# A change to a kernel

A Trainium2 kernel in raw Bass. Each change is traced through the code before it is run; then its result is given, and at the end why.

## The inputs

From the reference program:

~~~python
D_MODEL = 1024
BATCH = 1
SEQ = 256
DEPTH = 2
N_META = 16
BLOCK = 128
PAD = BLOCK - N_META
MLA_HEADS = 8
MLA_NOPE = 64
MLA_ROPE = 32
MLA_QK = MLA_NOPE + MLA_ROPE
MLA_V = 64
Q_LORA = 384
KV_LORA = 256
ROPE_BASE = 10000.0
FOX_HEADS = 8
FOX_DIM = 64
CONV_WIDTH = 3
D_FF = 4 * D_MODEL
EPS = 1e-6
NEG = -1e30
N_EVEN = (DEPTH + 1) // 2
N_ODD = DEPTH // 2
ATTN_SPLITS = (Q_LORA, KV_LORA, MLA_ROPE, FOX_HEADS * FOX_DIM, FOX_HEADS * FOX_DIM, FOX_HEADS * FOX_DIM, FOX_HEADS)
ATTN_IN = Q_LORA + KV_LORA + MLA_ROPE + 3 * FOX_HEADS * FOX_DIM + FOX_HEADS
MIX_OUT = MLA_HEADS * MLA_V + FOX_HEADS * FOX_DIM
N_MIXERS = 2
N_ATTN_LAYERS = (DEPTH + 1) // 2
N_MLSTM_LAYERS = DEPTH // 2
DA_HEADS = 8
DA_HEAD_DIM = 64
DA_V_DIM = 2 * DA_HEAD_DIM
DA_PROJ = 3 * DA_HEADS * 2 * DA_HEAD_DIM
Q_BLOCK = 128
REL_BUCKETS = 32
REL_MAX_DIST = 128
ML_HEADS = 4
ML_V_DIM = D_MODEL // ML_HEADS
ML_QK_DIM = ML_V_DIM // 2
ML_CHUNK = 64
CONV_WIDTH_2 = 4
D_FF_2 = 4 * D_MODEL
def setup_inputs(seed=0):
    out = dict(first_inputs(seed))
    for name, value in second_inputs(seed + 1).items():
        if name != "x":
            out[name + "_2"] = value
    return out
def setup_inputs(seed=0):
    import zlib
    import numpy as np
    out = dict(_drawn_inputs(seed))
    spreads = {}
    factors = {'g_mix': 3.331,
     'g_mlp': 3.057,
     'g_cq': 8.0,
     'g_ckv': 8.0,
     'g_q_mla': 8.0,
     'g_k_mla': 8.0,
     'g_q_fox': 8.0,
     'g_k_fox': 8.0,
     'b_forget': 64.0,
     'attn_lambda_q1_2': 200.0,
     'attn_lambda_k1_2': 3.395,
     'attn_lambda_q2_2': 23.208,
     'mlstm_norm_2': 13.216,
     'mlstm_b_i_2': 200.0,
     'mlstm_conv_b_2': 200.0,
     'mlstm_head_norm_2': 128.321,
     'rel_bias_2': 4.664,
     'attn_norm_2': 8.0,
     'attn_lambda_k2_2': 8.0,
     'attn_subln_2': 8.0,
     'mlp_norm_2': 8.0,
     'mlstm_conv_w_2': 4.613}
    for name, (base, spread) in spreads.items():
        noise = np.random.default_rng([zlib.crc32(name.encode()), seed]).standard_normal(out[name].shape)
        drawn = base * np.exp(spread * noise) if base else spread * noise
        out[name] = __import__('jax').numpy.asarray(drawn.astype(out[name].dtype))
    for name, factor in factors.items():
        out[name] = (out[name] * factor).astype(out[name].dtype)
    return out
~~~

## The kernel

This version passes the check below. Parts that the changes do not touch are left out, as marked.

~~~python
from contextlib import ExitStack
import concourse.bass as bass
from concourse import mybir
F32 = mybir.dt.float32
F32R = mybir.dt.float32r
ALU = mybir.AluOpType
ACT = mybir.ActivationFunctionType
P = 128
D = 1024
KB = D // P
N_META, SEQ = 16, 256
T = N_META + SEQ
HALO = N_META - 2
# ... lines 14 to 21 left out
HEADS = 8
# ... lines 23 to 25 left out
FOX = 64
# ... lines 27 to 29 left out
S = SEQ
# ... lines 31 to 37 left out
RING = 4
PSR = 4
# ... lines 40 to 70 left out
def plan():
# ... lines 72 to 84 left out
    add("a_of", "half", KB // 2, 2)
    add("a_om", "half", KB // 2, 2)
# ... lines 87 to 92 left out
    add("d_in", "std", 16, 2)
    add("d_v", "tok", 8, 2)
    add("d_out", "std", KB, 2)
# ... lines 96 to 116 left out
def build(nc, d, out):
    blocks, base = plan()
    n_blocks = len(blocks)
    B = {k: v[0] for k, v in base.items()}
# ... lines 121 to 124 left out
    counts = [("a_in", 19), ("a_uk", 16), ("a_of", 8), ("a_om", 8), ("up0", 32), ("dn0", 8), ("c_in", 24),
              ("c_out", 8), ("up1", 32), ("dn1", 8), ("d_in", 24), ("d_out", 8), ("up2", 32), ("dn2", 8),
# ... lines 127 to 133 left out
    FULL, HALOED, LAST = (0, T), (HALO, T - HALO), (N_META, S)
# ... lines 135 to 137 left out
    MLP = [HALOED, LAST, LAST, LAST]
    UPW = [d["w_mlp_up"][0], d["w_mlp_up"][1], d["mlp_w1_2"][0], d["mlp_w1_2"][1]]
    DNW = [d["w_mlp_down"][0], d["w_mlp_down"][1], d["mlp_w2_2"][0], d["mlp_w2_2"][1]]
    with ExitStack() as ctx:
# ... lines 142 to 147 left out
        PS = ctx.enter_context(nc.psum_tensor("PS", [P, 8, 512], F32))
# ... lines 149 to 228 left out
        w_hi, w_lo, w_used, psum_read = Z["w_hi"], Z["w_lo"], Z["w_used"], Z["psum_read"]
# ... lines 230 to 232 left out
        def raw_view(b):
# ... lines 234 to 241 left out
            if kind == "half":
# ... lines 243 to 248 left out
        def part_view(buf, b):
# ... lines 250 to 257 left out
            if kind in ("half", "tok"):
# ... lines 259 to 262 left out
        def half_view(view, half):
            n = view.shape[1] // 2
            return view[:, half * n:half * n + n]
# ... lines 266 to 278 left out
            return buf[:, i * S + m * w:i * S + (m + 1) * w]
        def d_tile_t(n, k=None):
            i = n % TS
            base = (n // TS * 3 + i) * P
            return d_pT[:, base:base + P * (i + 1)] if k is None else d_pT[:, base + k * P:base + (k + 1) * P]
        def d_score_bank(n):
            return 7 if n < 12 and n % 2 else 5
        def zb(buf, n):
            return buf[:, bass.ds(n * S, S)]
        def gain(n, k):
            which, col = GAIN[n]
            return (vec_a if which == "a" else vec_b)[:, bass.ds(k + col, 1)]
        def va(name, k=0, lo=0, hi=P):
            return vec_a[lo:hi, row_a[name] + k:row_a[name] + k + 1]
        def vb(name, k=0, lo=0, hi=P):
            return vec_b[lo:hi, row_b[name] + k:row_b[name] + k + 1]
        def f32(ap):
            return ap.bitcast(F32)
        def kpn(w):
# ... lines 298 to 304 stand in the diff
                return o + 2
            return (o + 1) % PSR if o < A_LEAD or o >= O["a_om"] else (o + 1) % 2
        def x_bank(k):
            return (k + 1) % 8
        N_A = 2 * HEADS * NT
        N_D = HEADS * TS
        M_BLOCKS = 3 * KB + 1
        M_TAIL = 3
        WARM = 24
        M_GATE = 4
        M_LAST = 22
        M_Z = (0, 1, 4, 5, None, 16, 17, 2, 3, 6, 7, 18, 19, 8, 9, 20, 21, 10, 11, 22, 23, 12, 13, 14, 15)
        QK_AT = (0, 2, 3, 1, 7, 9, 8, 10)
        QK_POOL = (2, 4, 7)
        QK_DVE = (0, 1, 3, 5, 6)
        CONV_AT = (0, 2, 8, 12, 14)
        QK_LOG = (2, 4, 8, 10, 13, 14, 16, 17)
        O_AT = (13, 14, 17, 18, 21)
        V_LAST = (6, 12, 16, 20)
        ROW_AT = (10, 13, 16, 19)
        S_AT = (11, 14, 17, 20)
        D_AT = (13, 16, 19, 22)
# ... lines 327 to 330 left out
        A_LEAD = 13
# ... lines 332 to 337 left out
        USED = {2 * j - 25: j for j in range(13, 19)} | {14 + 2 * u: 19 + u for u in range(HEADS)} | {32 + 4 * u: 27 + u for u in range(4)}
# ... lines 339 to 342 left out
        D_V_AT = (17, 19, 21, 23)
# ... lines 344 to 346 left out
        D_STEPS = 3 * KB
        D_T_BANK = 3
# ... lines 349 to 365 left out
        def o_bank(c, a):
            return (O["up3"] + FB - 4 + 2 * c + a + 1) % PSR
# ... lines 368 to 374 left out
        def _(sp):
# ... lines 376 to 401 left out
            half = HEADS * FOX // 2
# ... lines 403 to 405 left out
            linear("a_rest", wa, [fv, fq + half, fk + half, fv + half, 4 * P, 2 * P, 0])
# ... lines 407 to 409 left out
            for stage, rows in (("a_of", slice(KB // 2, KB)), ("a_om", slice(0, KB // 2))):
# ... lines 411 to 416 left out
            linear("d_in", d["attn_w_in_2"][0], [third * D + 2 * P * p for third, p in D_COLS])
            linear("d_out", d["attn_w_out_2"][0], range(0, D, 2 * P))
# ... lines 419 to 432 left out
        def _(act):
            A = nc.scalar.activation
            def split_hi(b, i=0, per=8):
                if b >= n_blocks:
                    return
                g = blocks[b][1]
                act.wait_ge(raw_ready[g % RAW], i * (16 * (per // 2 // RAW)) + 16 * (g // RAW + 1))
                if b >= RING:
                    act.wait_ge(w_used, i * per + (b - RING + 1))
                A(part_view(whi, b), raw_view(b), ACT.Copy).then_inc(w_hi, 1)
            def split_hi_half(b, half):
                if half == 0:
# ... lines 445 to 447 left out
                ins = A(half_view(part_view(whi, b), half), half_view(raw_view(b), half), ACT.Copy)
                if half:
# ... lines 450 to 461 left out
            def square(n, k, tok):
                act.wait_ge(Z["acc_ready"], 9 * n + k)
                A(sq[:, k % 2, 0:tok[1]], at(h, k, tok), ACT.Square).then_inc(Z["sq_ready"], 1)
# ... lines 465 to 475 left out
            def out_proj(stage, n, tok):
                for j in range(KB):
                    if j < KB - 1:
                        split_hi(B[stage] + j + RING)
                    residual(n, j, tok, (psum_read, O[stage] + j + 1))
                split_hi(B[stage] + KB - 1 + RING)
            def mlp(m, tok):
                up, dn, c0 = f"up{m}", f"dn{m}", FB * m
                def up_blocks(i):
                    for j in range(8):
                        if m:
                            split_hi(B[up] + j + RING + (8 * i if isinstance(i, int) else 0), 0 if isinstance(i, int) else i, 8)
# ... lines 488 to 491 left out
                        else:
# ... lines 493 to 496 left out
                            split_hi(B[up] + j + RING + (8 * i if isinstance(i, int) else 0), 0 if isinstance(i, int) else i, 8)
# ... lines 498 to 503 left out
                if m == 3:
                    for j in range(FB):
                        split_hi(B[dn] + j + RING)
# ... lines 507 to 510 left out
                with act.Fori(0, 2) as i:
                    for j in range(16):
                        if j < 15:
                            split_hi(B[dn] + j + RING, i, 16)
# ... lines 515 to 517 left out
                    split_hi(B[dn] + 15 + RING, i, 16)
# ... lines 519 to 543 left out
            split_hi(0)
            split_hi(1)
            for k in range(KB // 2, KB):
                x_high(k)
            split_hi(2)
            for k in range(KB // 2):
                x_square(k)
            split_hi(3)
            for k in range(KB // 2, KB):
                x_square(k)
            for b in (4, 5):
                split_hi(b)
# ... lines 556 to 596 left out
            for j in range(A_LEAD):
# ... lines 598 to 602 left out
                if j >= 2:
                    split_hi(B["a_in"] + j + RING)
# ... lines 605 to 618 left out
            for n in range(-1, N_A + 3):
# ... lines 620 to 632 left out
                for half in range(2):
                    if n - 1 - half in USED:
                        split_hi_half(USED[n - 1 - half] + RING, half)
                j = 12 + n // 2
                if 2 <= n <= 12 and n % 2 == 0:
                    act.wait_ge(psum_read, j + 1)
                    if j in LATENT:
                        c = LATENT[j]
                        g = va("g_cq", c) if c < CQB else va("g_ckv", c - CQB)
                        A(at(ch, c, FULL), a_z(z_in(j))[:, 0:T], ACT.Copy, scale=g).then_inc(Z["c_hi"], 1)
                        act.wait_ge(Z["rel_out"], 16)
                        A(LATENT_SQ[c], a_z(z_in(j))[:, 0:T], ACT.Square).then_inc(Z["c_sq"], 1)
                    else:
                        A(kpe[NOPE:QK, 2, :], kpe[NOPE:QK, 0, :], ACT.Square).then_inc(Z["c_sq"], 1)
                if n == 10:
                    act.wait_ge(Z["c_row"], 2)
                    A(lnv[:, :], rstd2[:, :], ACT.Ln).then_inc(Z["c_ln"], 1)
                    act.wait_ge(Z["c_ln"], 1)
                    A(lnv[:, :], lnv[:, :], ACT.Exp, scale=-0.5).then_inc(Z["c_ln"], 1)
# ... lines 652 to 664 stand in the diff
            norm(2, HALOED)
            for j in range(3 * KB):
                f = j % KB
                split_hi(B["c_in"] + j + RING)
                if KB <= j < 2 * KB:
                    act.wait_ge(psum_read, O["c_in"] + j + 1)
                    A(cy[:, f, :], gg[:, f, 0:S], ACT.Copy, scale=va("conv_w", f)).then_inc(Z["cc_w0"], 1)
                if j >= 2 * KB:
                    act.wait_ge(Z["cs_ready"], f + 1)
                    A(at(yh, f, LAST), cs[:, f % 2, :], ACT.Copy).then_inc(Z["y_hi"], 1)
            out_proj("c_out", 3, LAST)
            mlp(1, LAST)
            act.wait_ge(w_used, B["d_in"])
            act.wait_ge(Z["rel_spread"], 16)
            act.dma_start(dbias[:, :, :], bass.AP(rel_many.tensor, P - 1, [[HEADS * 3 * P - 1, P], [3 * P, HEADS], [1, S]]))\
                .then_inc(Z["bias_in"], 16)
            norm(4, LAST)
            def d_exp(n):
                act.wait_ge(Z["d_max"], n + 1)
# ... lines 684 to 693 left out
            def d_prob_t(n):
                w = P * (n % TS + 1)
                act.wait_ge(Z["d_t"], n + 1)
                A(d_tile_t(n), PS[:, D_T_BANK, 0:w], ACT.Copy).then_inc(Z["d_pt"], 1)
# ... lines 698 to 707 left out
                act.wait_ge(Z["d_ln"], hd + 1)
                A(d_rs[:, hd % 2, :], d_rs[:, hd % 2, :], ACT.Exp, scale=-0.5).then_inc(Z["d_rs"], 1)
            def d_rstd_last():
                act.wait_ge(Z["d_ss"], HEADS - 1)
                act.wait_ge(Z["d_res"], HEADS - 2)
                A(d_rs[:, :, :], PS[:, MISC, :].rearrange("p (a s) -> p a s", a=2), ACT.Ln, bias=lam[:, 7:8], scale=1.0 / P)\
                    .then_inc(Z["d_ln"], 1)
                act.wait_ge(Z["d_ln"], HEADS - 1)
                A(d_rs[:, :, :], d_rs[:, :, :], ACT.Exp, scale=-0.5).then_inc(Z["d_rs"], 1)
            def d_y_hi(hd):
                act.wait_ge(Z["d_res"], hd + 1)
                A(at(yh, hd, LAST), d_o[:, hd % 2, :], ACT.Copy).then_inc(Z["y_hi"], 1)
            for s in range(D_STEPS):
                for n in tiles_at(D_S_AT, s - 4):
                    d_prob_t(n)
                for hd in tiles_at(D_H_AT, s - 1):
                    d_square(hd)
                for hd in tiles_at(D_H_AT, s - 2):
# ... lines 726 to 732 stand in the diff
                    which, hd = D_QK[z]
                    if which == "q":
                        A(zb(dqh, hd), d_z(z), ACT.Copy).then_inc(Z["d_hi"], 1)
                    else:
                        if hd >= D_KEYS:
# ... lines 738 to 743 stand in the diff
                    d_weigh(n)
            d_prob_t(15)
            d_square(5)
            d_rstd(4)
            d_y_hi(3)
            d_square(6)
# ... lines 750 to 757 stand in the diff
            out_proj("d_out", 5, LAST)
            mlp(2, LAST)
            norm(6, LAST)
            def log_sum(t, x, done, n):
                A(t, x, ACT.Abs).then_inc(done, 1)
                act.wait_ge(done, n + 1)
                A(t, t, ACT.Exp, scale=-1.0).then_inc(done, 1)
                act.wait_ge(done, n + 2)
                A(t, t, ACT.Ln, bias=1.0).then_inc(done, 1)
            def gate_exp(f):
                act.wait_ge(Z["ms_arg"], f + 1)
                A(zb(og, f), zb(og, f), ACT.Exp).then_inc(Z["ms_done"], 1)
            def gate_log(f, j):
                act.wait_ge(psum_read, m_reads(j))
                if f >= 2:
                    act.wait_ge(Z["ms_arg"], f - 1)
                log_sum(act_r[:, f % 2, 0:S], zb(og, f), Z["ms_log"], 3 * f)
            def m_y_hi(hd):
# ... lines 776 to 805 left out
            def m_rstd(hd):
                r = hd % 2
                act.wait_ge(Z["m_ss"], hd + 1)
                A(m_rs[:, r, :], PS[:, MISC, S:2 * S], ACT.Ln, bias=eps[:, 0:1], scale=1.0 / ML_V).then_inc(Z["m_ln"], 1)
                act.wait_ge(Z["m_ln"], hd + 1)
                A(m_rs[:, r, :], m_rs[:, r, :], ACT.Exp, scale=-0.5).then_inc(Z["m_rs"], 1)
# ... lines 812 to 826 left out
                A(zb(mqk, f), zb(mz, f), ACT.Identity, bias=vb("mlstm_conv_b_2", f), scale=vb("mlstm_conv_w_2", 3 * KB + f))\
                    .then_inc(Z["mq_first"], 1)
            for j in range(M_LAST):
                if j - 1 in V_LAST:
                    m_read_values(V_LAST.index(j - 1))
                if j == M_GATE + 4:
                    act.wait_ge(Z["mg_rows"], 1)
                    act.dma_start(row_dram, mgate[:, 7:10:2, :]).then_inc(Z["row_out"], 16)
                if j == M_GATE + 5:
                    act.wait_ge(Z["row_out"], 16)
                    act.dma_start(m_row[:, 0, :, :], bass.AP(row_dram.tensor, 0, [[0, P], [S, 2], [1, S]])).then_inc(Z["row_in"], 16)
                    act.dma_start(m_row[:, 1:, :, :], bass.AP(row_dram.tensor, 2 * S, [[0, P], [2 * S, ML_HEADS - 1], [S, 2], [1, S]]))\
                        .then_inc(Z["rows_in"], 16)
                if j - 1 in D_AT:
                    m_den_log(D_AT.index(j - 1))
                if j == M_GATE + 2:
                    act.wait_ge(psum_read, m_reads(M_GATE))
                    A(mgate[:, 2, :], mgate[:, 1, :], ACT.Abs, bias=vb("mlstm_b_f_2", 0, 0, ML_HEADS)).then_inc(Z["mg_ln"], 1)
                    act.wait_ge(Z["mg_ln"], 1)
# ... lines 846 to 855 stand in the diff
                if j - 1 in D_AT:
                    m_square(D_AT.index(j - 1))
                if j in CONV_AT:
                    conv_first(QK_DVE[CONV_AT.index(j)])
                if j - 2 in QK_LOG:
                    qk_exp(QK_LOG.index(j - 2))
                if j - 1 in G_AT:
                    m_y_hi(G_AT.index(j - 1))
                if j in QK_LOG:
                    qk_log(QK_LOG.index(j))
                if j - 1 in L_AT:
                    gate_exp(L_AT.index(j - 1))
                if j in L_AT:
                    gate_log(L_AT.index(j), O_AT[L_AT.index(j)])
            split_hi(B["m_in"] + 22 + RING)
            gate_exp(4)
            gate_log(5, 22)
            m_den_log(3)
            gate_exp(5)
            m_den_exp(3)
            m_square(3)
            split_hi(B["m_in"] + 23 + RING)
            m_y_hi(2)
            gate_log(6, 23)
            m_rstd(3)
# ... lines 881 to 883 left out
            split_hi(B["m_in"] + 24 + RING)
# ... lines 885 to 903 left out
        def _(dve):
# ... lines 905 to 926 left out
            def split_lo(b, i=0, per=8):
                if b >= n_blocks:
                    return
                dve.wait_ge(w_hi, i * per + (b + 1))
                V.tensor_tensor(part_view(wlo, b), raw_view(b), f32(part_view(whi, b)), ALU.subtract).then_inc(w_lo, 1)
            def split_lo_half(b, half):
                dve.wait_ge(w_hi, b + 1)
                ins = V.tensor_tensor(half_view(part_view(wlo, b), half), half_view(raw_view(b), half),
                                      f32(half_view(part_view(whi, b), half)), ALU.subtract)
                if half:
                    ins.then_inc(w_lo, 1)
            def low_part(n, k, tok, i=0):
                kk = i * 4 + k
                dve.wait_ge(Z["x_hi"], i * 4 + (8 * n + k + 1))
                stt(at(xl, kk, tok), at(h, kk, tok), gain(n, kk), f32(at(xh, kk, tok)), ALU.mult, ALU.subtract)\
                    .then_inc(Z["x_ready"], 1)
            def halves(o, bk):
                return V.tensor_reduce(o, PS[:, bk, :].rearrange("p (a t) -> p t a", a=2), mybir.AxisListType.X, ALU.add)
            def out_proj(stage, n, tok):
                for j in range(KB):
                    dve.wait_ge(w_used, B[stage] + j + 1)
                    if n == 1:
                        V.tensor_tensor(at(h, j, tok), PS[:, bank(stage, j), 0:tok[1]], at(h, j, tok), ALU.add).then_inc(psum_read, 1)
                    else:
                        b = bank(stage, j)
# ... lines 952 to 961 stand in the diff
                    def hid_low(j):
                        dve.wait_ge(Z["hid_hi"], i * 8 + (c0 + j + 1))
                        dve.wait_ge(Z["hid_sq"], i * 8 + (2 + c0 + j + 1))
                        V.tensor_tensor(hid(hl, i * 8 + j, tok[1]), act_s[:, j % 2, 0:tok[1]],
                                        f32(hid(hh, i * 8 + j, tok[1])), ALU.subtract).then_inc(Z["hid_ready"], 1)
                    for j in range(8):
                        if m:
                            dve.wait_ge(w_used, i * 8 + (B[up] + j + 1))
                            if m > 1 or j > 1:
                                dve.wait_ge(Z["relu_done"], i * 8 + (c0 - FB + j - 1))
                            halves(tmp[:, j % 2, 0:S], bank(up, j)).then_inc(psum_read, 1)
                            if j:
                                hid_low(j - 1)
                        split_lo(B[up] + j + RING + (8 * i if isinstance(i, int) else 0), 0 if isinstance(i, int) else i, 8)
                        if not m or j == 7:
                            hid_low(j)
                with dve.Fori(0, FB // 8 - (m == 3)) as i:
                    up_blocks(i)
# ... lines 980 to 982 left out
                if m == 3:
                    for j in range(FB):
                        split_lo(B[dn] + j + RING)
# ... lines 986 to 1004 left out
                with dve.Fori(0, 2) as i:
                    for j in range(16):
# ... lines 1007 to 1020 left out
                        if j % 8 < 6:
                            split_lo(B[dn] + j + RING, i, 16)
                        else:
                            low_part(2 * m + 2, o, tok, i)
                        if j % 8 == 7:
                            split_lo(B[dn] + j - 1 + RING, i, 16)
                            split_lo(B[dn] + j + RING, i, 16)
# ... lines 1028 to 1066 left out
            split_lo(0)
            x_copy(1)
            split_lo(1)
# ... lines 1070 to 1072 left out
            split_lo(2)
            for k in range(3, KB):
                x_copy(k)
            for b in (3, 4, 5):
                split_lo(b)
# ... lines 1078 to 1090 left out
            def fox_norm(u):
# ... lines 1092 to 1094 left out
                for e in range(2):
                    half = slice(FOX * e, FOX * e + FOX)
                    ins = stt((aq, ak)[k][0:FOX, 2 * a + e, :], z[half, 0:T], gqs[half, 2 * k:2 * k + 1], ars[half, u % 4, :],
# ... lines 1098 to 1146 left out
            for j in range(A_LEAD):
# ... lines 1148 to 1151 left out
                if 2 <= j < A_LEAD - 1:
                    split_lo(B["a_in"] + j + RING)
# ... lines 1154 to 1189 left out
            def add_out(stage, q, n_half):
                if q % 2:
                    dve.wait_ge(w_used, B[stage] + q // 2 + 1)
                else:
                    dve.wait_ge(Z["a_half"], n_half + q // 2 + 1)
                V.tensor_tensor(at(h, q, HALOED), PS[:, a_bank(O[stage] + q), 0:HALOED[1]], at(h, q, HALOED), ALU.add)\
                    .then_inc(psum_read, 1)
            swap = [(p + ROPE // 2) % ROPE for p in range(ROPE)]
            k0, k1 = kpe[NOPE:QK, 0, :], kpe[NOPE:QK, 1, :]
            sums = PS[:, MISC, 0:T]
            s_kv, r_kv, t = rstd2[NOPE:P, :], lnv[NOPE:P, :], gkv[NOPE:P, :]
            for n in range(-1, N_A + 3):
                v = n - 14
                if 2 <= n < 12 and n % 2 == 0:
                    a_read(12 + n // 2)
                if n == -1:
                    a_max(1)
                elif 0 < n < N_A - 1:
                    a_max(n + 1)
                if n == 12:
# ... lines 1210 to 1215 stand in the diff
                    mla_read(v)
                if n == 11:
                    dve.wait_ge(Z["c_ln"], 2)
                    step(mul(s_kv, s_kv, r_kv))
                    step(mul(t, s_kv, r_kv))
                if n == 13:
                    step(mul(t, t, r_kv))
                if n in (1, 2, 3):
                    fox_norm(4 + n)
                if n == 5:
                    step(V.tensor_scalar(k1, k0, va("g_k_mla", 0, NOPE, QK), None, ALU.mult))
                if n == 6:
                    step(V.stream_shuffle(kpe[QK:P, 1, :], k1, swap))
                    dve.wait_ge(Z["c_sum"], 1)
                    V.tensor_scalar(kpe[NOPE:NOPE + 1, 2, :], sums[NOPE:NOPE + 1, :], QK * EPS, None, ALU.add).then_inc(Z["c_row"], 1)
                if n == 7:
                    step(mul(k0, kpe[QK:P, 1, :], rope[QK:P, :]))
                if n == 8:
# ... lines 1234 to 1240 stand in the diff
                if n == 10:
                    dve.wait_ge(Z["c_sum"], 2)
                    step(V.tensor_scalar(rstd2[:, :], sums, 1.0 / KV_LORA, EPS, ALU.mult, ALU.add))
                    dve.wait_ge(Z["c_row"], 1)
                    both_rows = [x.unsqueeze(1).broadcast_to((1, 2, T)) for x in (kpe[NOPE:NOPE + 1, 2, :], rstd2[NOPE:NOPE + 1, :])]
                    mul(asq[NOPE:NOPE + 1, 2:4, :], *both_rows).then_inc(Z["c_row"], 1)
                if n == 13:
                    mul(k0, k1, rstd2[NOPE:QK, :])
                    step(mul(kpe[QK:P, 0, :], k1, rstd2[NOPE:QK, :]))
                if 0 <= n - 17 < N_MLA:
                    mla_norm(n - 17)
                if n >= NT and n % NT == 0:
                    a_scale(n // NT - 1)
                if n == 12:
                    step(V.tensor_scalar(t, t, -0.5, 1.5, ALU.mult, ALU.add))
                    mul(s_kv, s_kv, t)
                if 12 + n // 2 in LATENT and 2 <= n <= 12 and n % 2 == 0:
                    latent_low(12 + n // 2)
                if n >= 8 and (n - 8) % (2 * NT) == 0:
                    p = (n - 8) // (2 * NT)
                    bl = (p + 4) % 8
                    dve.wait_ge(Z["y_hi"], p + 1)
                    V.tensor_tensor(at(yl, bl, FULL), PS[:, SIDE, 0:T], f32(at(yh, bl, FULL)), ALU.subtract).then_inc(Z["y_ready"], 1)
# ... lines 1264 to 1270 stand in the diff
                add_out("a_om", q, n_half)
            low_part(1, 0, HALOED)
            low_part(1, 1, HALOED)
            split_lo(B["a_om"] + RING)
            add_out("a_om", 4, n_half)
            low_part(1, 2, HALOED)
            low_part(1, 3, HALOED)
            for q in (5, 6):
                add_out("a_om", q, n_half)
                low_part(1, q - 1, HALOED)
            split_lo(B["a_om"] + 1 + RING)
            add_out("a_om", 7, n_half)
            for q in (6, 7):
                low_part(1, q, HALOED)
            for b in (2, 3):
                split_lo(B["a_om"] + b + RING)
            mlp(0, HALOED)
            wide = HALOED[1]
            norm(2, HALOED, True)
            for j in range(3 * KB):
                f, bk = j % KB, bank("c_in", j)
                dve.wait_ge(w_used, B["c_in"] + j + 1)
                if j < KB:
                    mul(cg[:, f, :], PS[:, bk, 0:wide], rstd2[:, 0:wide]).then_inc(psum_read, 1)
                    split_lo(B["c_in"] + j + RING)
                elif j < 2 * KB:
# ... lines 1297 to 1299 left out
                    split_lo(B["c_in"] + j + RING)
# ... lines 1301 to 1303 left out
                else:
# ... lines 1305 to 1310 left out
                    split_lo(B["c_in"] + j + RING)
# ... lines 1312 to 1326 left out
            dve.wait_ge(w_used, B["d_in"])
# ... lines 1328 to 1354 left out
                    .then_inc(Z["d_res"], 1)
            def d_y_low(hd):
                dve.wait_ge(Z["y_hi"], 16 + hd + 1)
                V.tensor_tensor(at(yl, hd, LAST), d_o[:, hd % 2, :], f32(at(yh, hd, LAST)), ALU.subtract).then_inc(Z["y_ready"], 1)
            def d_read_values(p):
                dve.wait_ge(w_used, B["d_in"] + D_V_AT[p] + 1)
                if p == 0:
                    dve.wait_ge(Z["d_rtok"], 1)
                for a in range(TS):
                    V.tensor_scalar(dvt[:, a, p * 2 * P:(p + 1) * 2 * P], PS[:, bank("d_in", D_V_AT[p] - 1 + a), 0:S], d_rt[:, a:a + 1],
                                    None, ALU.mult).then_inc(psum_read, 1)
            def d_lows(z):
                which, hd = D_QK[z]
                if which == "q":
                    q = slice((hd - 1) * S, (hd + 1) * S)
                    V.tensor_tensor(dql[:, q].rearrange("p (f s) -> p f s", f=2), d_zs(z)[:, :, :],
                                    f32(dqh[:, q]).rearrange("p (f s) -> p f s", f=2), ALU.subtract).then_inc(Z["d_lo"], 2)
                else:
                    k = hd % D_KEYS
# ... lines 1374 to 1380 stand in the diff
                    d_prob(n)
                for n in tiles_at(D_S_AT, s - 1):
                    dve.wait_ge(Z["bias_in"], 16)
                    d_max(n)
                for n in tiles_at(D_S_AT, s - 2):
                    d_ratio(n)
                for hd in tiles_at(D_H_AT, s - 2):
                    d_scale(hd)
                for hd in tiles_at(D_H_AT, s - 3):
                    d_y_low(hd)
                for z in tiles_at(D_QK_AT, s):
                    if z >= 4:
                        dve.wait_ge(Z["d_lo"], z - 3)
                    dve.wait_ge(w_used, B["d_in"] + s + 1)
# ... lines 1395 to 1406 stand in the diff
            d_y_low(4)
            d_scale(6)
            d_y_low(5)
            d_scale(7)
            d_y_low(6)
            d_y_low(7)
            split_lo(B["d_in"] + D_STEPS - 1 + RING)
            out_proj("d_out", 5, LAST)
            mlp(2, LAST)
            norm(6, LAST)
            dve.wait_ge(w_used, B["m_in"])
            def m_args(hd):
                if hd == 0:
                    dve.wait_ge(Z["row_in"], 16)
                    dve.wait_ge(Z["m_causal"], 2)
                else:
                    dve.wait_ge(Z["rows_in"], 16)
                for j in range(TS):
                    stt(m_e[:, hd % 2, j, j * P:S], m_row[:, hd, 1, j * P:S], m_u[:, j, hd:hd + 1], m_cut[:, 0:S - j * P], ALU.add, ALU.min)\
# ... lines 1426 to 1488 left out
            def conv_rest(u):
# ... lines 1490 to 1494 left out
                for back in (1, 2, 3):
                    ins = stt(acc_f[:, back:], z_f[:, 0:S - back], vb("mlstm_conv_w_2", (3 - back) * KB + f), acc_f[:, back:],
                              ALU.mult, ALU.add)
                    if back < 3:
# ... lines 1499 to 1501 left out
            for j in range(M_LAST):
# ... lines 1503 to 1510 left out
                if j - 1 in D_AT:
                    m_divide(D_AT.index(j - 1))
                if j - 3 in D_AT:
                    m_scale(D_AT.index(j - 3))
# ... lines 1515 to 1525 left out
                split_lo(B["m_in"] + j + RING)
# ... lines 1527 to 1537 left out
            split_lo(B["m_in"] + 22 + RING)
# ... lines 1539 to 1542 left out
            split_lo(B["m_in"] + 23 + RING)
# ... lines 1544 to 1550 left out
            split_lo(B["m_in"] + 24 + RING)
# ... lines 1552 to 1569 left out
        def _(pool):
            Gp = nc.gpsimd
            def sums(n, count, loop=False):
# ... lines 1573 to 1575 left out
                def add(k, i=0):
                    if n in (3, 5, 7) and k < KB - 1:
                        pool.wait_ge(w_used, B[("c_out", "d_out", "m_out")[n // 2 - 1]] + k + 2)
# ... lines 1579 to 1628 left out
            sums(1, HALOED[1])
            squares(0, HALOED[1])
            sums(2, HALOED[1], True)
# ... lines 1632 to 1634 left out
            for m in (1, 2, 3):
# ... lines 1636 to 1639 left out
                if m == 1:
                    pool.wait_ge(w_used, B["d_in"])
# ... lines 1642 to 1646 left out
                if m == 2:
                    def conv_pool(u):
# ... lines 1649 to 1654 left out
                        for back in (1, 2, 3):
                            term = mt1[:, f * S:(f + 1) * S - back]
                            pool.wait_ge(Z["mq_odd_step"], 6 * u + 2 * back - 1)
                            Gp.tensor_scalar(term, z_f[:, 0:S - back], vb("mlstm_conv_w_2", (3 - back) * KB + f), None, ALU.mult)\
                                .then_inc(Z["mq_odd_step"], 1)
                            pool.wait_ge(Z["mq_odd_step"], 6 * u + 2 * back)
                            Gp.tensor_tensor(acc_f[:, back:], acc_f[:, back:], term, ALU.add)\
                                .then_inc(Z["mq_odd_step" if back < 3 else "mq_conv_odd"], 1)
# ... lines 1663 to 1672 left out
                    silu_pool(0)
                    silu_pool(1)
                    conv_pool(1)
                    silu_pool(2)
                    silu_pool(3)
                    conv_pool(2)
                    for c in range(4, KB):
                        silu_pool(c)
        @block.tensor
        def _(pe):
            mm = nc.tensor.matmul
            def product(b, k, cols, xs_hi, xs_lo, dst, first, last):
                whi_b, wlo_b = cols(whi[b % RING], k), cols(wlo[b % RING], k)
                mm(dst, whi_b, xs_hi, start=first, stop=False)
                mm(dst, whi_b, xs_lo, start=False, stop=False)
                return mm(dst, wlo_b, xs_hi, start=False, stop=last)
            def paired(b, k, xs_hi, xs_both, dst, first, last):
                mm(dst.rearrange("p (a t) -> p a t", a=2), std_cols(whi[b % RING], k), xs_both, start=first, stop=False)
                return mm(dst[:, S:2 * S], std_cols(wlo[b % RING], k), xs_hi, start=False, stop=last)
# ... lines 1692 to 1698 stand in the diff
                        hd = (V_LAST.index(j) if j in V_LAST else V_LAST.index(j + 1))
                        pe.wait_ge(Z["m_vread"], TS * hd + 1 + (j in V_LAST))
                    else:
                        pe.wait_ge(psum_read, m_reads(j))
                elif O[stage] + o >= back:
                    pe.wait_ge(psum_read, i + (O[stage] + o - back + 1))
            def linear(stage, j, xhi, xlo, tok, ready=None, i=0, o=None, pair=False):
                b = B[stage] + j
                o = j if o is None else o
                free_bank(stage, o, i)
                pe.wait_ge(w_lo, i + (b + 1))
                order = [k for k, _ in ready[1]] if ready else range(KB)
                for n, k in enumerate(order):
                    if ready:
                        pe.wait_ge(ready[0], ready[1][n][1])
                    if pair:
                        last = paired(b, k, at(xhi, k, tok), both(xhi, k, tok), PS[:, bank(stage, o), :], n == 0, n == KB - 1)
                    else:
# ... lines 1717 to 1797 left out
            def a_free(o):
                back = PSR if o < A_LEAD or o >= O["a_om"] + 4 else 2
# ... lines 1800 to 1802 left out
                if 2 <= o - O["a_om"] < 4:
                    pe.wait_ge(Z["a_max"], N_A - 3 + o - O["a_om"])
                elif o >= back:
                    pe.wait_ge(psum_read, o - back + 1)
# ... lines 1807 to 1825 left out
            def a_part(stage, q, ks):
# ... lines 1827 to 1830 left out
                for k in ks:
                    pe.wait_ge(Z["y_ready"], k + 1 + (4 if stage == "a_om" else 0))
                    kk = k + (0 if stage == "a_om" else 4)
                    last = product(b, k, half_cols(q), at(yh, kk, HALOED), at(yl, kk, HALOED), PS[:, a_bank(o), 0:HALOED[1]],
# ... lines 1835 to 1946 left out
            for n in range(N_A + 2):
# ... lines 1948 to 1978 left out
                elif 45 <= n < 47:
                    a_part("a_om", n - 45, range(2))
                elif n == 47:
                    a_part("a_om", 0, range(2, 3))
                    a_part("a_om", 1, range(2, 3))
                elif n > 47:
                    a_part("a_om", n - 46, range(3))
            for q in range(4):
                a_part("a_om", q, range(3, 4))
            for q in range(4, KB):
                a_part("a_om", q, range(4))
            mlp(0, HALOED)
            for j in range(3 * KB):
                linear("c_in", j, xh, xl, HALOED if j < 2 * KB else LAST, x_blocks(2) if j == 0 else None, pair=j >= 2 * KB)
                if j == 1:
                    norm(2, HALOED[1])
            out_proj("c_out", 1, LAST)
            mlp(1, LAST)
            def d_values_in(j):
                b = B["d_in"] + j
                half = 0 if j + 1 in D_V_AT else 1
                pe.wait_ge(w_lo, b + 1)
                for a in range(TS):
                    rows = (N_META + a * P, P)
                    dst = PS[:, bank("d_in", j - half + a), 0:S]
                    if half == 0:
                        free_bank("d_in", j + a)
                    for kk in range(KB // 2):
                        k = half * (KB // 2) + kk
# ... lines 2008 to 2013 left out
            def d_rstd_tokens():
                pe.wait_ge(psum_read, O["d_in"] + 1)
# ... lines 2016 to 2033 left out
            def d_transpose(n):
# ... lines 2035 to 2037 left out
                for k in range(n % TS + 1):
                    last = nc.tensor.transpose(PS[:, D_T_BANK, k * P:(k + 1) * P], d_a[:, n % 2, k * P:(k + 1) * P], ident[:, :])
                last.then_inc(Z["d_t"], 1)
            def d_output(n):
                hd, i = n // TS, n % TS
                pe.wait_ge(Z["d_pt"], n + 1)
                if i == 0:
                    pe.wait_ge(psum_read, O["d_in"] + D_V_AT[hd // 2] + 1)
# ... lines 2046 to 2067 left out
                pe.wait_ge(Z["d_osq"], HEADS)
                pe.wait_ge(Z["d_ln"], HEADS - 2)
                mm(PS[:, MISC, :].rearrange("p (a s) -> p a s", a=2), ones[:, :], d_sq[:, :, :], start=True, stop=True).then_inc(Z["d_ss"], 1)
            def d_out(j, ks):
                b = B["d_out"] + j
                if ks[0] == 0:
                    free_bank("d_out", j)
                    pe.wait_ge(w_lo, b + 1)
                    if j == 3:
                        pe.wait_ge(Z["d_res"], HEADS)
                for k in ks:
                    pe.wait_ge(Z["y_ready"], 16 + k + 1)
                    last = paired(b, k, at(yh, k, LAST), both(yh, k, LAST), PS[:, bank("d_out", j), :], k == 0, k == KB - 1)
                if ks[-1] == KB - 1:
                    last.then_inc(w_used, 1)
            linear_first("d_in", xh, xl, LAST, x_blocks(4))
            norm(4, S)
            for s in range(2, D_STEPS):
                if s in D_QK_AT:
# ... lines 2087 to 2093 stand in the diff
                for n in tiles_at(D_O_AT, s):
                    d_output(n)
                for n in tiles_at(D_S_AT, s):
                    d_scores(n)
                for hd in tiles_at(D_H_AT, s - 1):
                    d_squares(hd)
                if s < D_STEPS - 1:
                    for n in tiles_at(D_S_AT, s - 3):
                        d_transpose(n)
# ... lines 2103 to 2111 stand in the diff
                for j in range(2):
                    d_out(j, range(k, k + 1))
            for j in range(2, KB):
                d_out(j, range(KB))
            mlp(2, LAST)
            def m_values_in(j):
                b = B["m_in"] + j
                half = int(j in V_LAST)
                pe.wait_ge(w_lo, b + 1)
                for a in range(TS):
                    rows = (N_META + a * P, P)
                    dst = PS[:, bank("m_in", j - half + a), 0:ML_V]
                    if half == 0:
                        free_bank("m_in", j + a)
                    for kk in range(KB // 2):
                        k = half * (KB // 2) + kk
                        first, final = k == 0, k == KB - 1
                        w_h, w_l = (w[b % RING][:, kk * 2 * P:(kk + 1) * 2 * P] for w in (whi, wlo))
                        mm(dst, at(xh, k, rows), w_h, start=first, stop=False)
# ... lines 2131 to 2182 left out
            for j in range(2, M_BLOCKS):
# ... lines 2184 to 2196 left out
                if j - 2 in D_AT:
                    m_squares(D_AT.index(j - 2))
                if j in D_AT:
                    m_sums(D_AT.index(j))
# ... lines 2201 to 2273 left out
~~~

## The check

Each version is built for the chip and then run in the instruction-level simulator with its race detector on. The run must end, and the outputs must be finite and agree with the reference within bounds. A version can fail by a data race, a semaphore race, a deadlock, NaN or inf, wrong values, a read of memory that it has not written, or a refusal by the build. The simulator fills memory that was never written with NaN and refuses most reads of bytes that still belong to an earlier tile. The race detector takes semaphore waits and drains, with what follows from them, as order. Queue order serves between TensorE's matmuls and transposes, except in the row-tile case below; on another engine it does not order a compute instruction's write after an earlier compute instruction's read, whatever the distance. It also counts as data races, when nothing orders them, two engines on one PSUM bank and 32-partition quadrant, reads included; two matmuls from different row tiles of one tiling mode into one bank and quadrant; and two Pool instructions in which different Q7 cores both read or both write the same 16 partitions, the cores being counted from each operand's start partition. A wait on an engine's compute instruction covers its earlier compute instructions. Most reads of SBUF or PSUM bytes last written under another tensor's name are refused, padding included.

## Change 1, to the kernel above

~~~diff
--- before.py
+++ after.py
@@ -298,7 +298,7 @@
             return w.rearrange("(k p) n -> p k n", p=P)
         def bank(stage, o):
             if stage == "d_in":
-                return o % 3
+                return o % 3 if o else D_T_BANK
             return (O[stage] + o + 1) % PSR
         def a_bank(o):
             if o in (4, 5):
@@ -652,13 +652,15 @@
                 if 0 <= n - 16 < N_MLA:
                     head_rstd(HEADS + n - 16)
             for q in range(KB):
+                if q in (2, 5):
+                    split_hi(B["a_om"] + q // 4 + RING)
                 residual(1, q, HALOED, (psum_read, O["a_om"] + q + 1), squared=q < 4)
-                if q in (1, 5):
-                    split_hi(B["a_om"] + q // 4 + RING)
             split_hi(B["a_om"] + 2 + RING)
-            for q in range(4, KB):
+            for q in range(4, 6):
                 square(1, q, HALOED)
             split_hi(B["a_om"] + 3 + RING)
+            for q in range(6, KB):
+                square(1, q, HALOED)
             mlp(0, MLP[0])
             act.wait_ge(Z["rel_out"], 16)
             act.dma_start(rel_many, bass.AP(rel_dram.tensor, 0, [[0, P], [1, HEADS * 3 * P]])).then_inc(Z["rel_spread"], 16)
@@ -726,7 +728,7 @@
                     d_rstd(hd)
                 for hd in tiles_at(D_H_AT, s - 3):
                     d_y_hi(hd)
-                if s < D_STEPS - 1:
+                if s < D_STEPS - 1 and s != 4:
                     split_hi(B["d_in"] + s + RING)
                 for z in tiles_at(D_QK_AT, s - 1):
                     act.wait_ge(psum_read, O["d_in"] + s)
@@ -738,6 +740,8 @@
                             act.wait_ge(Z["d_s"], TS * (hd - D_KEYS + 1))
                         A(dkh[0:DV, hd % D_KEYS, 0, :], d_z(z)[0:DV, :], ACT.Copy)
                         A(dkh[DV:P, hd % D_KEYS, 1, :], d_z(z)[DV:P, :], ACT.Copy).then_inc(Z["d_hi"], 1)
+                if s == 4:
+                    split_hi(B["d_in"] + s + RING)
                 for n in tiles_at(D_S_AT, s - 1):
                     d_exp(n)
                 for n in tiles_at(D_S_AT, s - 2):
@@ -750,8 +754,8 @@
             d_square(7)
             d_rstd(5)
             d_y_hi(4)
+            d_rstd_last()
             d_y_hi(5)
-            d_rstd_last()
             d_y_hi(6)
             d_y_hi(7)
             split_hi(B["d_in"] + D_STEPS - 1 + RING)
@@ -846,10 +850,12 @@
                     A(mgate[:, 2, :], mgate[:, 2, :], ACT.Exp, scale=-1.0).then_inc(Z["mg_ln"], 1)
                     act.wait_ge(Z["mg_ln"], 2)
                     A(mgate[:, 2, :], mgate[:, 2, :], ACT.Ln, bias=1.0).then_inc(Z["mg_ln"], 1)
+                if j - 2 == D_AT[0]:
+                    m_rstd(0)
                 split_hi(B["m_in"] + j + RING)
                 if j - 1 in D_AT:
                     m_den_exp(D_AT.index(j - 1))
-                if j - 2 in D_AT:
+                if j - 2 in D_AT[1:]:
                     m_rstd(D_AT.index(j - 2))
                 if j - 1 in ROW_AT:
                     m_weights(ROW_AT.index(j - 1))
@@ -952,10 +958,11 @@
                         V.tensor_tensor(tmp[:, j % 2, 0:S], PS[:, b, 0:S], at(h, j, tok), ALU.add).then_inc(Z["out_half"], 1)
                         dve.wait_ge(Z["out_half"], KB * (n // 2 - 1) + j + 1)
                         V.tensor_tensor(at(h, j, tok), PS[:, b, S:2 * S], tmp[:, j % 2, 0:S], ALU.add).then_inc(psum_read, 1)
-                    if j < KB - 1:
+                    if j < KB - 2:
                         split_lo(B[stage] + j + RING)
                     low_part(n, j, tok)
-                split_lo(B[stage] + KB - 1 + RING)
+                for b in (KB - 2, KB - 1):
+                    split_lo(B[stage] + b + RING)
             def mlp(m, tok):
                 up, dn, c0 = f"up{m}", f"dn{m}", FB * m
                 def up_blocks(i):
@@ -1210,6 +1217,9 @@
                     a_read(18)
                 if 0 <= n < N_A:
                     a_turn(n)
+                for half in range(2):
+                    if n - 3 - half in USED and n - 3 - half >= 32:
+                        split_lo_half(USED[n - 3 - half] + RING, half)
                 if n == 0:
                     split_lo(B["a_in"] + A_LEAD - 1 + RING)
                 if 0 <= v < N_MLA:
@@ -1234,7 +1244,7 @@
                     step(mul(k1, k1, rope[NOPE:QK, :]))
                 if n == 9:
                     step(V.tensor_tensor(k1, k1, k0, ALU.add))
-                if n == 14:
+                if n == 15:
                     dve.wait_ge(Z["c_sum"], 3)
                     V.tensor_scalar(asq[QK:QK + 1, 0:2, :], sums[QK:QK + 1, :].unsqueeze(1).broadcast_to((1, 2, T)),
                                     EPS * QK / Q_LORA, EPS * EPS * QK, ALU.mult, ALU.add).then_inc(Z["c_row"], 1)
@@ -1264,7 +1274,7 @@
                 if n >= 31 and n % 2 and n < 31 + 2 * KB:
                     add_out("a_of", (n - 31) // 2, N_MLA // 2)
                 for half in range(2):
-                    if n - 2 - half in USED:
+                    if n - 2 - half in USED and n - 2 - half < 32:
                         split_lo_half(USED[n - 2 - half] + RING, half)
             n_half = N_MLA // 2 + KB // 2
             for q in range(4):
@@ -1374,7 +1384,7 @@
                     V.tensor_tensor(dkl[0:DV, k, 0, :], d_z(z)[0:DV, :], f32(dkh[0:DV, k, 0, :]), ALU.subtract)
                     V.tensor_tensor(dkl[DV:P, k, 1, :], d_z(z)[DV:P, :], f32(dkh[DV:P, k, 1, :]), ALU.subtract).then_inc(Z["d_lo"], 1)
             for s in range(D_STEPS):
-                if s == 3:
+                if s == 5:
                     dve.wait_ge(Z["d_rt"], 1)
                     V.tensor_copy(d_rt[:, :], PS[:, MISC, 0:TS]).then_inc(Z["d_rtok"], 1)
                 for n in tiles_at(D_S_AT, s - 3):
@@ -1395,12 +1405,14 @@
                     mul(d_z(z), PS[:, bank("d_in", s), 0:S], rstd[:, 0:S]).then_inc(psum_read, 1)
                 for p in tiles_at(D_V_AT, s):
                     d_read_values(p)
-                if s < D_STEPS - 1:
+                if s < D_STEPS - 1 and s != 4:
                     split_lo(B["d_in"] + s + RING)
                 for z in tiles_at(D_QK_AT, s - 1):
                     if z % 4:
                         dve.wait_ge(Z["d_hi"], z + 1)
                         d_lows(z)
+                if s == 4:
+                    split_lo(B["d_in"] + s + RING)
             d_scale(4)
             d_y_low(3)
             d_scale(5)
@@ -1692,7 +1704,7 @@
             def std_cols(buf, k):
                 return std(buf[:, :])[:, k, :]
             def free_bank(stage, o, i=0):
-                back = 3 if stage == "d_in" or stage == "d_out" and o < 3 else PSR
+                back = 3 if stage == "d_in" and o != 3 or stage == "d_out" and o < 3 else PSR
                 if stage == "m_in" and o >= PSR:
                     j = o - PSR
                     if j in V_LAST or j + 1 in V_LAST:
@@ -2087,7 +2099,7 @@
                     linear("d_in", s, xh, xl, LAST)
                 else:
                     d_values_in(s)
-                if s == 2:
+                if s == 3:
                     d_rstd_tokens()
                 if s == D_STEPS - 1:
                     d_transpose(N_D - 1)
@@ -2103,9 +2115,9 @@
             for n in range(12, N_D):
                 d_output(n)
             d_squares(5)
-            for j in range(2):
-                d_out(j, range(3))
+            d_out(0, range(3))
             d_squares_last()
+            d_out(1, range(3))
             for j in range(2):
                 d_out(j, range(3, 4))
             for k in range(4, KB):
~~~

### Trace

1. The hunks, in diff order:
 - `bank`: `d_in` block 0 moves from PSUM bank 0 to `D_T_BANK` = 3.
 - ACT after `a_om`: two `split_hi` calls move, and `square(1, 6..7)` follows the last split.
 - ACT `d_in`: at s = 4 the `split_hi` goes after the q/k copies.
 - ACT: `d_rstd_last` precedes `d_y_hi(5)`.
 - ACT: `m_rstd(0)` precedes a split.
 - DVE `out_proj`: the split of block KB-2 moves to the end.
 - DVE attention: half splits with USED key >= 32 go one step later and to an earlier place in the body. The `c_row` row moves from n = 14 to n = 15.
 - DVE `d_in`: the `d_rt` copy moves from s = 3 to s = 5, and the split at s = 4 goes later.
 - PE `free_bank`: `d_in` o = 3 takes back = 4.
 - PE: `d_rstd_tokens` moves to s = 3, and `d_squares_last` precedes `d_out(1, range(3))`.

2. Numbers for the bank change. `counts` gives 19+16+8+8+32+8+24+8+32+8 = 163 reads before `d_in`, so O["d_in"] = 163 if O is the running sum; its defining lines are left out. An independent test is `d_out`. O["d_out"] = 187 puts its blocks 0, 1, 2 and 3 in banks 0, 1, 2 and 3. `d_in` 21, 22 and 23 sit in banks 0, 1 and 2, exactly three back. That matches `stage == "d_out" and o < 3` with back 3. Block 3 in bank 3, the transpose bank, has its own `d_res` wait. The remainder 163 % 4 = 3 is therefore confirmed.

3. Last users before `d_in`. `(O[stage] + o + 1) % PSR` puts read index 159 in bank 0, 160 in bank 1, 161 in bank 2 and 162 in bank 3. Index 162 is output 7 of `dn1`, the last output of that MLP.

4. Does block 0 wait for that last user? `free_bank` with o = 0 still has back = 3, since only o = 3 was exempted. It waits for psum_read >= 163 + 0 - 3 + 1 = 161, which covers indices up to 160. Old bank 0 needed index 159, so the old wait was enough. New bank 3 needs index 162, hence psum_read >= 163. Two reads are missing. If `linear_first` also frees block 1 beforehand, its wait is 162, covering index 161, still one short.

5. Could the weight wait close it? `d_in` 0 and 1 are `dn1` blocks 28 and 29 plus RING, so they are split on DVE at j = 12 and 13 of the last trip. There j % 8 is 4 and 5, and `split_lo` runs directly. Output 7 belongs to j = 15, followed by `low_part` and then `split_lo` of 14 and 15. Thus w_lo for `d_in` 0 and 1 arrives before the read of bank 3 and does not cover it.

6. Could the activation wait close it? `low_part(2 * m + 2, o, tok, i)` increments `x_ready` per 128-row block, as each output is read. A matmul on x block 7 would be behind the read of index 162. The first matmul on block 0, which starts the group, needs only an early count when x is taken in ready order. The bodies of `x_blocks` and `linear_first` are left out. The printed `linear` waits per k through `ready[1][n][1]`, which shows that style of wait. PE queue order puts this matmul after `dn1`'s own matmuls, but says nothing of DVE's read.

7. Consequence: the `d_in` 0 matmul on bank 3, all quadrants, is unordered against DVE's two adds of `PS[:, b, ...]` for `dn1` output 7. The Trainium skill's PSUM page says that a TensorE write and a VectorE read on one bank and quadrant collide with no arbitration. It is a write over unread data as well.

8. The remaining `d_in` banks. Block 3 goes to bank 0, whose user is 159; back 4 waits for 163, which is ample. Block 4 goes to bank 1, whose user is block 1; back 3 waits for 165, which covers it. Transposes into bank 3 come after scores, which depend on q/k blocks read later than block 0 by the same DVE, so that reuse closes.

9. DVE `out_proj`: does postponing `split_lo(KB-2+RING)` block `low_part(n, 7)`? That needs `out_proj` block 7, whose low split was issued at j = 3. Its high part needs only h block 7. No cycle forms, and the w_lo order 6, 7 is kept.

10. `d_rstd_last` early on ACT waits for d_ss >= 7 and d_res >= 6. PE `d_squares_last` needs d_osq 8, from `d_square(7)` before it, and d_ln 6, from `d_rstd(5)` before it. d_res 6 is `d_scale(5)`, which sits behind `d_y_low(3)` and needs `d_rstd(5)` and, of the `d_y_hi` calls, none later than `d_y_hi(3)`. `d_scale(6)` follows `d_y_low(4)`, fed by `d_y_hi(4)`. No cycle.

11. `d_rstd_tokens` at s = 3 waits for psum_read O + 1, and DVE copies at s = 5. The first use, `d_read_values(0)`, is at s = 17 and waits on d_rtok. The deferred s = 4 splits wait on copies fed by block 4 already computed; they feed block 8, which is four later. Both close.

12. USED splits: keys 32 to 44 on DVE now run at n = 35 to 48, inside the range ending at 50, each once and in order. ACT issues its halves at n = key + 1 and key + 2, earlier than DVE's key + 3 and key + 4. For `c_row` at n = 15, the first `mla_norm` is at n = 17 and the earlier increments keep their order; PE's consumer lines are left out. `m_rstd(0)` moves ahead of one split only; m_ss comes from `m_squares` at j - 2 on blocks already split.

13. Weighing: the reorderings traced close where their lines are visible. Bank 3 does not, because block 0 of `d_in` is guarded for index 160 while the bank's occupant is index 162. The only escape would be a wait in the unprinted `linear_first` or `x_blocks`. The forecast is an unordered PE write against a DVE read in PSUM bank 3, met before wrong values can be compared.

Verdict before the run: it fails with a data race (chance of passing: 17 in 100).

### Result

The version failed with a data race.

~~~text
PsumBankConflict: PSUM bank conflict (core 0): DVE READ(PS) and the earlier PE WRITE(PS) both use PSUM bank 3, partitions 0-31, and nothing orders them: the earlier instruction is PE instruction #4365 and engine DVE is only synchronized with PE instructions through #4353.
Prior Instruction I-11937 :  PE Matmult out=[dt.float32@PS_set+1536:[[4096, 128], [1, 256]]] in=[dt.float32r@x2_set+1648:[[4352, 128], [1, 256]], dt.float32r@wlo3_set+384:[[1024, 128], [1, 128]]] start_tensor_calc=False stop_tensor_calc=False tile_size=(128, 128) tile_position=(0, 0) 
Current Instruction I-5770 : DVE TensorReduce wait:S[w_used]>=R[DVE_tmp_5717] out=[dt.float32@tmp_set+272:[[544, 128], [1, 256]]] in=[dt.float32@PS_set+1536:[[4096, 128], [1, 256], [256, 2]]] op=AluOpType.add axis=AxisListType.X  update:S[psum_read]++1
~~~

## Trying a fix

Step 4 found it: the reported TensorReduce reads `dn1` output 7, index 162, in bank 3; PE #4365 is a `d_in` block 0 matmul, beyond #4353. `bank` moved it there. Waiting for `O["d_in"]` reads before `linear_first` closes this whatever its unprinted body waits for.

~~~diff
--- before.py
+++ after.py
@@ -2093,4 +2093,5 @@
                 if ks[-1] == KB - 1:
                     last.then_inc(w_used, 1)
+            pe.wait_ge(psum_read, O["d_in"])
             linear_first("d_in", xh, xl, LAST, x_blocks(4))
             norm(4, S)
~~~

The wait for 163 counts the read of index 162, so every matmul of block 0 follows it. DVE's last `dn1` read needs only matmuls that PE has already issued, so no cycle forms. Block 3 in bank 0 and the transposes in bank 3 look covered. The risk is a second fault later on, in the moved `d_rt` copy, `d_rstd_last` or `m_rstd(0)`, which the first run never reached; their visible waits close, so a pass is likelier. Chance of passing: 82 in 100.

The patched version passed the check.

The pass confirms that waiting for 163 reads orders block 0 behind the reader and brings no deadlock here; it was not run on a chip. That the reader is `dn1` output 7 rests on left-out lines. The patch cures the fault and keeps the bank move, but gives up any start of blocks 0 and 1 before the last `dn1` read. `free_bank` still reaches only 161 for o = 0 and could be mended instead.

## Why change 1 failed

Unless something else orders the two, a free wait must reach the index that last used the new bank. Bank 3's last user is 162, and `back = 3` reaches only 160. Before the change block 0 sat in bank 0, last used by 159, so the same wait for 161 protected it. On a chip, the PSUM page says, a TensorE write and a VectorE read of one bank and quadrant at the same time collide without arbitration; the unread output could also be overwritten.

The trace in hindsight. Step 4 decided it, with step 3's bank for index 162; the recount of 163 and 161 agrees. Step 7 is false in "DVE's two adds": the reader in the message is one TensorReduce over both halves. Step 5's "Output 7 belongs to j = 15" and step 6's view of `linear_first` and `x_blocks` rested on left-out lines; the failing run shows that no hidden wait ordered the pair. Step 11 names the wrong block: at s = 4 the copies come from `tiles_at(D_QK_AT, s - 1)`, so block 3 feeds them, and ACT's wait for `O["d_in"] + s` covers block 3 and not block 4; its conclusion still holds. The reorderings of steps 9 to 12 also stand in the patched version, so none was a second fault for this check.

To carry over. When a block is moved to another PSUM bank, recompute which output index last used that bank and compare it with the count that the block's own free wait reaches; a wait that was enough for the old bank can fall short for the new one.
